# A change to a kernel

A Trainium2 kernel in Tile. Each change is traced through the code before it is run; then its result is given, and at the end why.

## The inputs

From the reference program:

~~~python
D_MODEL = 1024
BATCH = 1
SEQ = 1024
DEPTH = 2
GRID_W = 64
CTX_LEN = 256
EPS = 1e-6
N_MOD = 6
RET_HEADS = 4
RET_DK = 128
RET_DV = 128
RET_CHUNK = 128
ROPE_BASE = 10000.0
FNET_GROUPS = 4
FNET_CH = 128
DN_HEADS = 4
DN_DK = 128
DN_DV = 128
DN_CHUNK = 64
DN_CONV = 3
SGU_GROUPS = 4
SGU_CH = 128
SGU_CHUNK = 128
MOE_GROUPS = 4
MOE_EXP_PER_GROUP = 8
MOE_EXPERTS = MOE_GROUPS * MOE_EXP_PER_GROUP
MOE_TOP_K = 2
MOE_HIDDEN = 512
MOE_BLOCK = 128
RET_QK = RET_HEADS * RET_DK
RET_V = RET_HEADS * RET_DV
FNET_W = FNET_GROUPS * FNET_CH
E_K = RET_QK
E_V = 2 * RET_QK
E_G = 2 * RET_QK + RET_V
E_F = 2 * RET_QK + 2 * RET_V
EVEN_IN = E_F + FNET_W
EVEN_MIX = RET_V + FNET_W
DN_QK = DN_HEADS * DN_DK
DN_V = DN_HEADS * DN_DV
SGU_W = SGU_GROUPS * SGU_CH
O_K = DN_QK
O_V = 2 * DN_QK
O_Z = 2 * DN_QK + DN_V
O_A = O_Z + DN_V
O_U = O_A + 4 * DN_HEADS
O_S = O_U + SGU_W
ODD_IN = O_S + SGU_W
ODD_MIX = DN_V + SGU_W
kernel_name = 'hybrid_prefix_diffusion_block'
F32 = jnp.float32
~~~

The reference program's inputs, by name, type and shape:

~~~text
x: float32 [1, 1024, 1024]
c: float32 [1, 1024]
ctx: float32 [1, 256, 1024]
c_ctx: float32 [1024]
norm1_w: float32 [2, 1024]
norm2_w: float32 [2, 1024]
ada_w: float32 [2, 1024, 6144]
ada_b: float32 [2, 6144]
even_w_in: float32 [1, 1024, 2560]
ret_decay_logit: float32 [1, 2, 4]
ret_gn_w: float32 [1, 512]
even_w_out: float32 [1, 1024, 1024]
odd_w_in: float32 [1, 1024, 3088]
dn_conv_w: float32 [1, 3, 1536]
dn_a_log: float32 [1, 2, 4]
dn_dt_bias: float32 [1, 2, 4]
dn_norm_w: float32 [1, 128]
sgu_w: float32 [1, 4, 128, 128]
sgu_b: float32 [1, 4, 128]
odd_w_out: float32 [1, 1024, 1024]
router_g_w: float32 [2, 1024, 4]
router_g_b: float32 [2, 4]
router_e_w: float32 [2, 1024, 32]
router_e_b: float32 [2, 32]
moe_w_gate: float32 [2, 32, 1024, 512]
moe_w_up: float32 [2, 32, 1024, 512]
moe_w_down: float32 [2, 32, 512, 1024]
final_norm_w: float32 [1024]
~~~

## The kernel

This version passes the check below. Parts that the changes do not touch are left out, as marked.

~~~python
import math
from contextlib import ExitStack
import numpy as np
import concourse.bass as bass
import concourse.tile as tile
from concourse import mybir
F32 = mybir.dt.float32
F32R = mybir.dt.float32r
BF16 = mybir.dt.bfloat16
F16 = mybir.dt.float16
I32 = mybir.dt.int32
AF = mybir.ActivationFunctionType
OP = mybir.AluOpType
AX = mybir.AxisListType
PSUM = bass.MemoryType.PSUM
DRAM = bass.MemoryType.DRAM
P = 128
D = 1024
KD = D // P
NCTX = 256
NLAT = 1024
NTOK = NCTX + NLAT
# ... lines 23 to 29 stand in the diff
    inv = np.power(np.float32(10000.0), -(np.arange(32, dtype=np.float32)) / np.float32(32)).astype(np.float32)
    row = (t // 64).astype(np.float32)
    col = (t % 64).astype(np.float32)
    ang = np.concatenate([row[:, None] * inv, col[:, None] * inv], -1).astype(np.float32).astype(np.float64)
    cs, sn = np.cos(ang).T.astype(np.float32), np.sin(ang).T.astype(np.float32)
    c["rope_c"] = np.concatenate([cs, cs], 0)
    c["rope_s"] = np.concatenate([sn, -sn], 0)
    k = np.arange(128)
    th = 2 * np.pi * ((k[:, None] * k[None, :]) % 128) / 128
    nrm = 2.0 ** -8.5
    c["ch_cs"] = (np.concatenate([np.cos(th), -np.sin(th)], 1) * nrm).astype(np.float32)
    p = (np.arange(8)[:, None] + 8 * np.arange(128)[None, :])
    th = 2 * np.pi * ((k[:, None, None] * p[None]) % 1024) / 1024
    c["tok_cs"] = np.stack([np.cos(th), np.sin(th)], 2).astype(np.float32).reshape(128, -1)
    p = (np.arange(2)[:, None] + 2 * np.arange(128)[None, :])
    th = 2 * np.pi * ((k[:, None, None] * p[None]) % 256) / 256
    c["tokc_cs"] = (2 * np.stack([np.cos(th), np.sin(th)], 2)).astype(np.float32).reshape(128, -1)
    c["ident"] = np.eye(128, dtype=np.float32)
    i = np.arange(128)
    c["dist"] = np.abs(i[:, None] - i[None, :]).astype(np.float32)
    c["pos"] = np.stack([127.0 - i, i, np.zeros(128), np.zeros(128)], 1).astype(np.float32)
    c["row1"] = np.tile(np.concatenate([i + 1.0, 128.0 - i])[None], (128, 1)).astype(np.float32)
    c["tri_s"] = (i[:, None] < i[None, :]).astype(np.float32)
    c["tri_ui"] = (i[:, None] <= i[None, :]).astype(np.float32)
    c["tri_li"] = (i[:, None] >= i[None, :]).astype(np.float32)
    mk = []
    for l in range(7):
        b = 1 << l
        blk = (i[:, None] // (2 * b)) == (i[None, :] // (2 * b))
        odd = (i // b) % 2 == 1
        low = blk & odd[:, None] & ~odd[None, :]
        if l == 0:
            mk += [(np.eye(128) - low) / 4096, (np.eye(128) - low.T) / 4096]
        else:
            mk += [(np.eye(128) - low)[:, ~odd] / 4096, (np.eye(128) - low.T)[:, odd] / 4096]
    c["lvl"] = np.concatenate(mk, 1).astype(np.float32)
    c["far"] = np.concatenate([np.where(i[:, None] <= i[None, :], 0.0, -1e30), np.where(i[:, None] >= i[None, :], 0.0, -1e30)], 1).astype(np.float32)
    c["desc"] = np.tile((8.0 - np.arange(8))[None], (128, 1)).astype(np.float32)
    c["iota"] = np.tile(np.arange(128)[None], (128, 1)).astype(np.float32)
    tv = [list(range(10)), [n - 2 for n in ORDER1] + [0, 0]]
    c["tokv"] = np.concatenate([2.0 * (np.array(x)[None] * 128 + i[:, None]) + 1 for x in tv], 1).astype(np.float32)
    return c
CONSTS = host_consts()
class InOrder:
    def __init__(self, emit, engine):
        self.emit, self.engine, self.last = emit, engine, None
    def __getattr__(self, name):
        def call(*a, **k):
            r = getattr(self.engine, name)(*a, **k)
            if self.last is not None:
                self.emit.after(r, self.last)
            self.last = r
            return r
        return call
class Ordered:
    def __init__(self, emit, nc):
        self.tensor, self.vector, self.scalar = [InOrder(emit, e) for e in (nc.tensor, nc.vector, nc.scalar)]
        self.gpsimd, self.sync = nc.gpsimd, nc.sync
class Emit:
    def __init__(self, tc, t, out, dbg=None):
        self.tc, self.nc, self.t, self.out = tc, tc.nc, t, out
        self.dbg = dbg or {}
    def copy_act(self, out, in_, scale=1.0):
        self.nc.scalar.activation(out, in_, AF.Copy, scale=scale)
    def rsqrt(self, pool, x, n, name, scale=1.0, eps=EPS):
        v = self.nc.vector
        xe = pool.tile([P, n], F32, name=name + "_x", tag=name + "_x")
        xh = pool.tile([P, n], F32, name=name + "_h", tag=name + "_h")
        y = pool.tile([P, n], F32, name=name + "_y", tag=name + "_y")
        s = pool.tile([P, n], F32, name=name + "_s", tag=name + "_s")
        si = pool.tile([P, n], I32, name=name + "_i", tag=name + "_i")
        v.tensor_scalar(out=xe, in0=x, scalar1=scale, scalar2=eps, op0=OP.mult, op1=OP.add)
        v.tensor_scalar(out=xh, in0=xe, scalar1=-0.5, scalar2=None, op0=OP.mult)
        v.tensor_scalar(out=si, in0=xe.bitcast(I32), scalar1=1, scalar2=None, op0=OP.logical_shift_right)
        v.tensor_scalar(out=y.bitcast(I32), in0=si, scalar1=-1.0, scalar2=float(0x5F3759DF), op0=OP.mult, op1=OP.add)
        for _ in range(3):
            v.tensor_tensor(out=s, in0=y, in1=y, op=OP.mult)
            v.tensor_tensor(out=s, in0=s, in1=xh, op=OP.mult)
            v.scalar_tensor_tensor(out=y, in0=s, scalar=1.5, in1=y, op0=OP.add, op1=OP.mult)
        return y
    def after(self, inst, other):
        self.tc.add_manual_dep(inst.ins, other.ins.name, mybir.DependencyInfo(mybir.DependencyClass.NoSync, mybir.DependencyReason.DATA), reason="order")
    def split(self, pool, raw, shape, name, after=None):
# ... lines 113 to 336 left out
    def inproj0(self, st, hT, W, wsp, sg, ps, bg, pool):
# ... lines 338 to 358 left out
        for u, (s, b) in enumerate(units):
            what, ch = seq[s]
            t0, n = BLKS[b]
            if b == 0:
                if what == "k" and ch == 0:
# ... lines 364 to 367 left out
                if what == "q" and ch == 0:
                    ret = self.ret_begin(ps)
                if ch % 2 == 0:
                    pieces = self.wpiece(wsp, W, cols[what] + ch * P)
                w[s] = next(pieces)
                if what == "f":
# ... lines 374 to 378 left out
            if what == "f":
                nc.scalar.activation(ft[ch][:, t0:t0 + n], acc[:, 0:n], AF.Copy)
            else:
                self.evac0(what, ch, b, t0, n, acc, sg, rope)
# ... lines 383 to 393 left out
    def evac0(self, what, ch, b, t0, n, acc, sg, rope):
        nc = self.nc
        e = sg.tile([P, 512], F32, name="e", tag="e")
        dst = {"q": self.qT_d, "k": self.kT_d, "g": self.gT_d}[what]
        if what in "qk" and b > 0:
# ... lines 399 to 404 left out
        else:
            nc.scalar.activation(e[:, 0:n], acc[:, 0:n], AF.Silu if what == "g" else AF.Copy)
# ... lines 407 to 722 left out
    def route_part(self, ps, a, n, tag):
# ... lines 724 to 789 left out
        Bs = [sm(P) for _ in range(2 if n == 1 else 3)]
# ... lines 791 to 897 left out
    def moe(self, layer, t0, tail=None):
# ... lines 899 to 905 left out
        with ExitStack() as st:
# ... lines 907 to 989 left out
            def first(e):
                ahead(10)
                w = [have.pop(0) for _ in range(6)]
# ... lines 993 to 1004 left out
            for e in range(32):
                nxt = first(e + 1) if e < 31 else None
                if e > 0:
                    next(over, 0)
# ... lines 1009 to 1062 left out
    def layer1(self):
# ... lines 1064 to 1081 left out
        with ExitStack() as s1:
# ... lines 1083 to 1107 left out
            self.wo.update(self.load_wout(None, t["odd_w_out"][0], self.wsc, (3, 2), wo_at))
            mm, hh = self.mm, {}
            for i in range(10):
                if 0 < i < 8:
                    while self.steps < 7 + i // 2:
                        next(self.chain)
                    mm[i] = self.dn_out(self.co, ps, ORDER1[i])
                if 0 < i < 9:
                    hh[i - 1] = self.outproj(1, wk, ps, ORDER1[i - 1], *mm.pop(i - 1), self.wo)
                if i > 1:
                    self.router(1, wk, ps, i - 2, *hh.pop(i - 2))
                    if i - 2 in (2, 5, 7):
                        self.route_part(ps, *{2: (0, 3, "c0"), 5: (3, 3, "c0"), 7: (6, 2, "c1")}[i - 2])
            ckst.close()
    def delta_chain(self, ck, ps):
        S = [ck.tile([P, 4, P], F32, name=f"S{d}", bufs=1) for d in range(2)]
        self.OF = {}
        o0, o1 = list(range(10)), [1, 0] + list(range(9, 1, -1))
        for j in range(10):
            self.steps = j
            gens = [self.dn_chunk(ck, ps, o[j], d, S[d], j) for d, o in enumerate((o0, o1))]
            while gens:
                gens = [g for g in gens if next(g, 0) is None]
                if gens:
                    yield
            self.steps = j + 1
            yield
    def combine(self, wk, i):
        nc = self.nc
        v = nc.vector
        x = wk.tile([P, D], F32, name="x", tag="x", bufs=3)
        y = wk.tile([P, 2, D], F32, name="y2", tag="y2")
        r0 = i * P
        nc.sync.dma_start(y, self.y2_d[2 * r0:2 * r0 + 2 * P, :].rearrange("(p k) d -> p k d", k=2))
        if i in (0, 2):
            self.G2 = self.bcast(wk, self.mod_row(0, 1 if i < 2 else 0, 5), "G2")
        nc.sync.dma_start(x, self.x1_d[r0:r0 + P, :])
        (v if i == 0 else nc.gpsimd).tensor_tensor(out=y[:, 0], in0=y[:, 0], in1=y[:, 1], op=OP.add)
        v.tensor_tensor(out=y[:, 0], in0=y[:, 0], in1=self.G2, op=OP.mult)
        v.tensor_tensor(out=x, in0=x, in1=y[:, 0], op=OP.add)
        if i >= 2:
            nc.gpsimd.dma_start(self.x2_d[r0:r0 + P, :], x)
        ss = wk.tile([P, 1], F32, name="ss", tag="ss")
        xn = wk.tile([P, D], F32, name="xn", tag="xn", bufs=3)
        nc.scalar.activation(xn, x, AF.Square, accum_out=ss)
        r = self.rsqrt(wk, ss, 1, "nr", scale=1.0 / D)
        nc.scalar.activation(xn, x, AF.Copy, scale=r)
        return xn
    def inproj_s(self, sg, ps, i, hT):
        nc = self.nc
        v = nc.vector
        b, o = self.place(i)
        if i == 1:
            acc = ps.tile([P, 512], F32, name="acc", tag="acc", bufs=3)
            w = self.ws[1]
            for k in range(KD):
                self.mm3(acc[0:16, 0:256], w[0][:, k, 248:264], w[1][:, k, 248:264], hT[0][0][:, k, :], hT[0][1][:, k, :], k == 0, k == KD - 1)
            ac = sg.tile([16, 256], F32, name="ac", tag="e")
            nc.scalar.activation(ac, acc[0:16, 0:256], AF.Copy)
            tp = ps.tile([P, 2, 16], F32, name="tp", tag="tp", bufs=2)
            for j in range(2):
                self.nc.tensor.transpose(tp[:, j, :], ac[:, j * P:(j + 1) * P], self.ident[0:16, 0:16])
            v.tensor_copy(self.abt[:, 0:2, :], tp)
        if i < 2:
            return
        s = sg.tile([P, 512], F32, name="s", tag="e")
        for half, w in enumerate(self.ws):
            acc = ps.tile([P, 512], F32, name="acc", tag="acc", bufs=3)
            for k in range(KD):
                self.mm3(acc[:, 0:264], hT[b][0][:, k, o:o + P], hT[b][1][:, k, o:o + P], w[0][:, k, :], w[1][:, k, :], k == 0, k == KD - 1)
            n = 264 if half == 0 else 248
            nc.scalar.activation(s[:, half * 264:half * 264 + n], acc[:, 0:n], AF.Gelu)
            if half:
                v.tensor_copy(self.abt[:, i, :], acc[:, 248:264])
        nc.gpsimd.dma_start(self.s_d[i * P:(i + 1) * P, :], s)
        s6 = sg.tile([P, 4, 6], F32, name="s6", tag="s6")
        for g in range(4):
            v.bn_stats(out=s6[:, g, :], in_=s[:, g * P:(g + 1) * P])
            v.bn_aggr(out=self.smv[:, i - 2, g, :], in_=s6[:, g, :])
    def sgu(self, sg, ps, i, wsT, sb):
        nc = self.nc
        v = nc.vector
        s = self.flat(sg, self.s_d[i * P:(i + 1) * P, :], "e")
        for _ in range(6):
            yield
        for g in range(4):
            v.tensor_scalar(out=s[:, g, :], in0=s[:, g, :], scalar1=self.smv[:, i - 2, g, 0:1], scalar2=self.smv[:, i - 2, g, 1:2], op0=OP.subtract, op1=OP.mult)
        yield
        tp = ps.tile([P, 4, P], F32, name="tp", tag="tp", bufs=2)
        for g in range(4):
            self.nc.tensor.matmul(tp[:, g, :], lhsT=s[:, g, :], rhs=wsT[:, g, :], start=True, stop=True)
        v.tensor_tensor(out=s, in0=tp, in1=sb, op=OP.add)
        nc.gpsimd.dma_start(self.gsT_d.rearrange("(g p) t -> p g t", p=P)[:, :, i * P:(i + 1) * P], s)
        for _ in range(5):
            yield
    def inproj1(self, hT, raw, cp, sg, ps, pool, h0st, ckst, wo_at):
        tc, nc, t = self.tc, self.nc, self.t
        v = nc.vector
        W = t["odd_w_in"][0]
        cw = cp.tile([P, 12, 3], F32, name="cw")
        for j in range(3):
            nc.sync.dma_start(cw[:, :, j], t["dn_conv_w"][0, j:j + 1, :].rearrange("a (b p) -> p (a b)", p=P))
        pst, gst = ExitStack(), ExitStack()
        nw = self.cst.tile([P, 1], F32, name="dnw")
        nc.sync.dma_start(nw, t["dn_norm_w"].rearrange("a p -> p a"))
        self.wo, self.wsc = {}, [nw] * 4 + [None] * 4
        gp = self.sp = pool(gst, name="gp", bufs=1)
        dp = pool(gst, name="dp", bufs=3)
        wsT = cp.tile([P, 4, P], F32, name="wsT")
        sb = cp.tile([P, 4, P], F32, name="sb")
        nc.sync.dma_start(sb, t["sgu_b"].rearrange("a g p -> a (g p)").to_broadcast([P, 512]).rearrange("q (g p) -> q g p", g=4))
        order = (0, 1, 9, 2, 8, 3, 7, 4, 6, 5)
        nc = self.nc = Ordered(self, nc)
        v = nc.vector
        now, live = [0], []
        def start(g, every=1):
            live.append((g, every, now[0]))
# ... lines 1225 to 1231 stand in the diff
            yield from self.dn_gates(gp, ps)
            var = gp.tile([P, 32], F32, name="var")
            v.tensor_copy(var.rearrange("p (i g) -> p i g", g=4), self.smv[:, :, :, 1])
            r = self.rsqrt(gp, var, 32, "sr")
            v.tensor_copy(self.smv[:, :, :, 1], r.rearrange("p (i g) -> p i g", g=4))
            for i in range(0, 10, 3):
                yield from self.dn_decay(dp, order[i:i + 3])
        def preps():
            g = [self.dn_prep(pp, ps, n, 8 if i else 2) for i, n in enumerate(order)]
            k = 0
            while g:
                for x in [x for i, x in enumerate(g[:3]) if k >= 11 * (i + 10 - len(g)) - (6 if i + 10 - len(g) else 0)]:
                    if next(x, 0) == 0:
                        g.remove(x)
                k += 1
                yield
        def sgus():
            for n in range(2, 10):
                yield from self.sgu(sg, ps, n, wsT, sb)
        def piece(s):
            c0 = (512, 1024, 0, 1536, 2064)[s // 4] + s % 4 * P
            r = raw.tile([P, KD, P], F32, name="raw1", tag="raw1")
            nc.sync.dma_start(r, W[:, c0:c0 + P].rearrange("(k p) c -> p k c", p=P))
            w[s] = self.wring.tile([P, 2112], F32R, name="wr", tag="raw")[:, 0:2048].rearrange("p (s k c) -> p s k c", s=2, k=KD)
            for _ in range(4):
                yield
            nc.scalar.activation(w[s][:, 0], r, AF.Copy)
            yield
            for k in (0, 4):
                v.tensor_tensor(out=w[s][:, 1, k:k + 4], in0=r[:, k:k + 4], in1=w[s][:, 0, k:k + 4].bitcast(F32), op=OP.subtract)
                yield
        w = {}
        names = [(what, ch) for what in "kvqzu" for ch in range(4)]
        units = [(s, b) for s in range(18) for b in range(3) if b or s < 8] + [(s, b) for b in (1, 2) for s in (18, 19)]
        for s in range(2):
            for _ in piece(s):
                pass
        gate = gates()
        start(gate)
        for s, b in units:
            if s + 2 not in w and s + 2 < 20:
                start(piece(s + 2))
            what, ch = names[s]
            conv = {"k": 4, "v": 8, "q": 0}.get(what)
            if (what, ch, b) == ("v", 0, 0):
                for _ in gate:
                    pass
                gst.close()
                pp = self.sp = pool(pst, name="pp1", bufs=1)
# ... lines 1281 to 1287 stand in the diff
                self.chain = self.delta_chain(ck, ps)
            if (what, ch, b) == ("z", CHAIN0, 1):
                for _ in prep:
                    pass
                pst.close()
# ... lines 1293 to 1298 stand in the diff
                self.mm3(acc[:, 0:n], w[s][:, 0, k, :], w[s][:, 1, k, :], hT[b][0][:, k, :], hT[b][1][:, k, :], k == 0, k == KD - 1)
                if k in ((2, 5, 7) if b == 0 else (1, 2, 3, 5, 6, 7)):
                    beat()
            if conv is None:
                e = sg.tile([P, 512], F32, name="e", tag="e")
                nc.scalar.activation(e, acc, AF.Silu if what == "z" else AF.Gelu)
                nc.gpsimd.dma_start((self.zT_d if what == "z" else self.uT_d)[ch * P:(ch + 1) * P, t0:t0 + n], e)
            else:
                start(self.conv1(sg, ps, what, ch, b, n, conv, cw, acc))
            if s == 19:
                self.wo.update(self.load_wout(None, t["odd_w_out"][0], self.wsc, [(1,), (0,)][b - 1], wo_at))
            if s == 18 and b == 2:
                self.mm = {0: self.dn_out(self.co, ps, ORDER1[0])}
        self.nc = tc.nc
    def conv1(self, sg, ps, what, ch, b, n, conv, cw, acc):
        nc = self.nc
        v = nc.vector
        L = NCTX if b == 0 else NLAT
        if b < 2:
            self.xr = sg.tile([P, NLAT + 2], F32, name="xr", tag="xr")
            v.memset(self.xr[:, 0:1], 0.0)
            v.memset(self.xr[:, L + 1:L + 2], 0.0)
        xr = self.xr
        o = 1 + (512 if b == 2 else 0)
        nc.scalar.activation(xr[:, o:o + n], acc[:, 0:n], AF.Copy)
        if b == 1:
            return
        yield
        y = sg.tile([P, NLAT], F32, name="cy", tag="cy")[:, 0:L]
        c = conv + ch
        nc.scalar.activation(y, xr[:, 1:L + 1], AF.Copy, scale=cw[:, c, 1:2])
        yield
        v.scalar_tensor_tensor(out=y, in0=xr[:, 0:L], scalar=cw[:, c, 0:1], in1=y, op0=OP.mult, op1=OP.add)
        yield
# ... lines 1333 to 1339 stand in the diff
            for j in range(0, L // P, 4):
                m = min(4, L // P - j)
                tp = ps.tile([P, 4, P], F32, name="tp", tag="tp", bufs=2)
                for q in range(m):
                    nc.tensor.transpose(tp[:, q, :], yt[:, j + q, :], self.ident)
                nc.scalar.activation(yt[:, j:j + m], tp[:, 0:m], AF.Copy)
                yield
            nc.gpsimd.dma_start(self.v_d[g0:g0 + L, ch * P:(ch + 1) * P].rearrange("(m p) c -> p m c", p=P), yt)
# ... lines 1348 to 1354 stand in the diff
            nc.tensor.matmul(p[:, m:m + 1], lhsT=xr[:, m * P:(m + 1) * P], rhs=self.one, start=True, stop=True)
        s = self.rq if what == "q" else self.rk1
        n0 = 0 if what == "q" else g0 // P
        v.tensor_copy(s[:, n0:n0 + L // P, ch], p[:, 0:L // P])
        if ch == 3:
            yield
            f = s[:, n0:n0 + L // P].rearrange("p m h -> p (m h)")
            v.tensor_copy(f, self.rsqrt(self.sp, f, L // 32, f"qr{b}"))
    def gate_weights(self, sg, ps, wsT):
        nc = self.nc
        wsr = sg.tile([P, 4, P], F32, name="e", tag="e")
        nc.sync.dma_start(wsr, self.t["sgu_w"][0].rearrange("g p q -> p g q"))
        yield
        yield
        yield
        yield
        tp = ps.tile([P, 4, P], F32, name="tp", tag="tp", bufs=2)
        for g in range(4):
            self.nc.tensor.transpose(tp[:, g, :], wsr[:, g, :], self.ident)
        nc.scalar.activation(wsT, tp, AF.Copy)
    def dn_gates(self, gp, ps):
        nc, t = self.nc, self.t
        v = nc.vector
        rt = self.rt
        al = gp.tile([P, 8], F32, name="al")
        dt = gp.tile([P, 8], F32, name="dtb")
        nc.sync.dma_start(al, t["dn_a_log"].rearrange("a d h -> a (d h)").to_broadcast([P, 8]))
        nc.sync.dma_start(dt, t["dn_dt_bias"].rearrange("a d h -> a (d h)").to_broadcast([P, 8]))
        tri = gp.tile([P, 3, P], F32, name="tri3")
        nc.sync.dma_start(tri[:, 0], t["k_tri_ui"])
        nc.sync.dma_start(tri[:, 1], t["k_tri_li"])
        v.memset(tri[:, 2], 1.0)
        self.far = gp.tile([P, 2, P], F32, name="far")
        nc.sync.dma_start(self.far, t["k_far"].rearrange("p (d c) -> p d c", d=2))
        def T(name, pool=gp):
            return pool.tile([P, 10, 8], F32, name=name)
        x, u, gl = T("gx_"), T("gu_"), T("gl_")
        self.beta, self.G, self.eg, self.et, self.el, self.neg = [T(n, rt) for n in ("dbeta", "dG", "deg", "det", "del", "dneg")]
        bc = lambda a: a[:, None, :].to_broadcast([P, 10, 8])
        nc.scalar.activation(al, al, AF.Exp)
        v.tensor_scalar(out=al, in0=al, scalar1=-1.0, scalar2=None, op0=OP.mult)
        v.tensor_tensor(out=x, in0=self.abt[:, :, 0:8], in1=bc(dt), op=OP.add)
        v.scalar_tensor_tensor(out=u, in0=x, scalar=-1.0, in1=x, op0=OP.mult, op1=OP.max)
        nc.scalar.activation(u, u, AF.Exp, scale=-1.0)
        nc.scalar.activation(self.beta, self.abt[:, :, 8:16], AF.Exp, scale=-1.0)
        nc.scalar.activation(u, u, AF.Ln, bias=1.0)
        v.tensor_scalar(out=x, in0=x, scalar1=0.0, scalar2=None, op0=OP.max)
        v.tensor_tensor(out=x, in0=x, in1=u, op=OP.add)
        v.tensor_tensor(out=gl, in0=x, in1=bc(al), op=OP.mult)
        v.tensor_scalar(out=self.beta, in0=self.beta, scalar1=1.0, scalar2=None, op0=OP.add)
        v.reciprocal(self.beta, self.beta)
        for _ in range(6):
            yield
        g = ps.tile([P, 2, 10, 8], F32, name="gps", tag="tp", bufs=2)
        for d in range(2):
            self.nc.tensor.matmul(g[:, 0, :, 4 * d:4 * d + 4], lhsT=tri[:, d], rhs=gl[:, :, 4 * d:4 * d + 4], start=True, stop=True)
        self.nc.tensor.matmul(g[:, 1], lhsT=tri[:, 2], rhs=gl, start=True, stop=True)
        v.tensor_copy(self.G, g[:, 0])
        nc.scalar.activation(self.eg, g[:, 0], AF.Exp)
        nc.scalar.activation(self.el, g[:, 1], AF.Exp)
        v.tensor_tensor(out=x, in0=g[:, 1], in1=self.G, op=OP.subtract)
        nc.scalar.activation(self.et, x, AF.Exp)
        v.tensor_scalar(out=self.neg, in0=self.eg, scalar1=-1.0, scalar2=None, op0=OP.mult)
        yield
        yield
        tp = ps.tile([80, P], F32, name="gtp", tag="tp", bufs=2)
        self.nc.tensor.transpose(tp, self.G.rearrange("p a b -> p (a b)"), self.ident)
        rw = gp.tile([80, P], F32, name="rw_")
        v.tensor_copy(rw, tp)
        nc.gpsimd.dma_start(self.row_d, rw)
        yield
    def dn_decay(self, dp, chunks):
        nc = self.nc
        gs = []
        for n in chunks:
            g = dp.tile([P, 8, P], F32, name="dec", tag="dec")
            src = self.row_d[n * 8:n * 8 + 8, :].rearrange("(a r) c -> a (r c)", a=1)
            nc.sync.dma_start(g.rearrange("p h c -> p (h c)"), src.to_broadcast([P, 1024]))
            gs.append(g)
        for _ in range(5):
# ... lines 1435 to 1442 left out
        for _ in range(3):
# ... lines 1444 to 1460 left out
    def dn_prep(self, pp, ps, n, lead):
# ... lines 1462 to 1471 left out
        for _ in range(lead):
# ... lines 1473 to 1688 left out
~~~

## The check

Each version is built for the chip and then run in the instruction-level simulator with its race detector on. The run must end, and the outputs must be finite and agree with the reference within bounds. A version can fail by a data race, a semaphore race, a deadlock, NaN or inf, wrong values, a read of memory that it has not written, or a refusal by the build. The simulator fills memory that was never written with NaN and refuses most reads of bytes that still belong to an earlier tile. Tile gives a tile its slot at its first write; tiles of one tag take their slots in the order in which the code first writes them, while other ready work may be reordered; a deadlock over slots is found when the kernel is built. The race detector takes semaphore waits and drains, with what follows from them, as order. Queue order serves between TensorE's matmuls and transposes, except in the row-tile case below; on another engine it does not order a compute instruction's write after an earlier compute instruction's read, whatever the distance. It also counts as data races, when nothing orders them, two engines on one PSUM bank and 32-partition quadrant, reads included; two matmuls from different row tiles of one tiling mode into one bank and quadrant; and two Pool instructions in which different Q7 cores both read or both write the same 16 partitions, the cores being counted from each operand's start partition. A wait on an engine's compute instruction covers its earlier compute instructions. Most reads of SBUF or PSUM bytes last written under another tensor's name are refused, padding included.

## Change 1, to the kernel above

~~~diff
--- before.py
+++ after.py
@@ -23,7 +23,7 @@
 EPS = 1e-6
 BLKS = [(0, 256), (256, 512), (768, 512)]
 ORDER1 = [5, 6, 4, 7, 3, 8, 2, 9]
-CHAIN0, CHAIN = 1, 3
+CHAIN0, CHAIN = 1, 2.7
 def host_consts():
     c = {}
     t = np.arange(NLAT)
@@ -1225,7 +1225,8 @@
         def beat():
             now[0] += 1
             for x in list(live):
-                if (now[0] - x[2]) % x[1] == 0 and next(x[0], 0) == 0:
+                n = now[0] - x[2]
+                if int(n / x[1]) > int((n - 1) / x[1]) and next(x[0], 0) == 0:
                     live.remove(x)
         def gates():
             yield from self.gate_weights(sg, ps, wsT)
@@ -1281,7 +1282,6 @@
                 self.dn_prep_begin(pp, sg)
                 prep = preps()
                 live.insert(0, (prep, 1, now[0]))
-                start(sgus())
             if (what, ch, b) == ("q", 0, 1):
                 h0st.close()
                 ck = pool(ckst, name="ck", bufs=2, side="right")
@@ -1293,6 +1293,7 @@
                 self.ofp = pool(ckst, name="of", bufs=1, side="right")
                 self.co = pool(ckst, name="co", bufs=1, side="right")
                 start(self.chain, CHAIN)
+                start(sgus())
             t0, n = BLKS[b]
             acc = ps.tile([P, 512], F32, name="acc", tag="acc", bufs=3)
             for k in range(KD):
@@ -1333,7 +1334,8 @@
         v.scalar_tensor_tensor(out=y, in0=xr[:, 2:L + 2], scalar=cw[:, c, 2:3], in1=y, op0=OP.mult, op1=OP.add)
         yield
         nc.scalar.activation(y, y, AF.Silu)
-        yield
+        for _ in range(3 if what == "v" else 1):
+            yield
         g0 = 0 if b == 0 else NCTX
         if what == "v":
             yt = y.rearrange("p (m c) -> p m c", c=P)
@@ -1348,7 +1350,7 @@
             return
         nc.gpsimd.dma_start((self.kT_d if what == "k" else self.qT_d)[ch * P:(ch + 1) * P, g0:g0 + L], y)
         nc.scalar.activation(xr[:, 0:L], y, AF.Square)
-        for _ in range(6 if what == "k" else 2):
+        for _ in range(6 if what == "k" else 3):
             yield
         p = ps.tile([P, 8], F32, name="qn", tag="tp", bufs=2)
         for m in range(L // P):
~~~

### Trace

1. The hunks.
 - `CHAIN0, CHAIN = 1, 2.7`: the interval of the delta chain, formerly 3.
 - `beat()`: the modulo becomes a floor comparison of `n / x[1]`, for every generator in `live`.
 - At `("v", 0, 0)`, `start(sgus())` goes away.
 - At `("z", CHAIN0, 1)`, `start(sgus())` comes after `start(self.chain, CHAIN)`. It touches `gsT_d`, tag "e" and the PSUM tag "tp".
 - `conv1`: the v path yields 3 times after Silu instead of once.
 - `conv1`: the q path yields 3 times instead of 2 before tag "tp" is taken for `qn`.

2. Does the new `beat()` skip or double a step at interval 1? With `x[1]` = 1, n = 1 gives 1 > 0, n = 2 gives 2 > 1, n = 84 gives 84 > 83. That is one `next` per beat, as before. At 2.7, n = 1 and 2 give 0, n = 3 gives 1 > 0, n = 6 gives 2 > 1. At n = 27 the quotient lies at 10 or just under, which moves a step by a beat at most. The values are host Python and reach no instruction. No fault here.

3. Does the chain get far enough for `self.mm = {0: self.dn_out(self.co, ps, ORDER1[0])}`? That line stands at the end of unit (18, 2). The chain now steps more often: 78 beats give int(78 / 2.7) = 28 steps, where interval 3 gave 26. The demand for chunk 5 is therefore met no later than before. What stays undone is driven by `while self.steps < 7 + i // 2: next(self.chain)` in `layer1`. The chain thus has a drain outside the loop.

4. Do the longer waits in `conv1` leave a conv unfinished? For v with b = 2 there are four yields up to the second `scalar_tensor_tensor`, one more after it counted within them, then Silu and 3, then one per group of four chunks (L // P = 8, so 2). The store is reached on about the tenth `next`. Many units follow (7, 2), so it runs. For q, channel 3 starts after (11, 2). Units (12, 1) and (12, 2) give 12 beats before `for _ in prep`. The yields before the final `rsqrt` are 4, 1, 3 and 1, and it comes on the tenth `next` or sooner. It is met. Whether `dn_prep` reads `v_d` or `rq` earlier than that lies in lines left out, and is not judged.

5. Does `sgus()` still finish? This generator has to be counted. `sgu` yields 6 times after the load of `s_d`, once after the `tensor_scalar` loop, and 5 times after the store to `gsT_d`: 12 in all. `for n in range(2, 10)` makes 8 calls, so 96 yields, and the store of call m (from 0) is issued on `next` number 12m + 8.

6. The beats that remain from the new start. `names` puts z at s = 12 to 15, so ("z", 1, 1) is unit (13, 1). From there `units` holds s = 13, 14, 15, 16, 17 with b = 1, 2, which is 10 units. Then come (18, 1), (19, 1), (18, 2), (19, 2). That makes 14 units. Each has b > 0 and beats at k in (1, 2, 3, 5, 6, 7), six times. The start precedes the k loop of (13, 1), so that unit counts in full: 14 * 6 = 84 beats, hence 84 calls of `next`.

7. By hand: first trip, beat 1 loads `s_d` for n = 2 and beat 8 stores its columns. Middle trip, n = 5 loads on beat 37 and stores on beat 44. Call n = 8 loads on beat 73, stores on beat 80, and beat 84 stops at its last yield. Call n = 9 would begin on beat 85 and store on beat 92. Neither beat exists.

8. Does anything drain the rest? `gate` and `prep` are kept by name and drained with `for _ in gate` and `for _ in prep`. `sgus()` is bound to no name; only `live`, local to `inproj1`, holds it. After the last unit comes `self.nc = tc.nc`, with no loop over `live`. `layer1` can call only `next(self.chain)`. With the old start at unit (4, 0) there were far more than 96 beats, so the passing code had no need of a drain.

9. Consequence: `gsT_d` columns 1152 to 1279 are never written by `nc.gpsimd.dma_start(self.gsT_d...)`. `ORDER1` ends with 9, and `dn_out`/`outproj` run on it at i = 7 and 8. The line that reads `gsT_d` is left out, but the gated half of the mixture for chunk 9 has no other printed source.

10. Weighing: the loss of chunk 9 is arithmetic and holds on every schedule. The other hunks close. The forecast is a read of `gsT_d` bytes that were never written; since the simulator fills those with NaN, the same fault could be reported as NaN instead, and as wrong values only if the buffer held older data.

Verdict before the run: it reads memory that it has not written, or goes out of bounds (chance of passing: 4 in 100).

### Result

The version produced NaN or inf.

~~~text
NonfiniteError: gsT1_d_12441 has 65536 nan elements, 100%
~~~

## Trying a fix

Steps 5 to 9 found it. The 65536 NaN elements of gsT1_d_12441 are 512 rows by 128 tokens, one chunk: n = 9, whose store needs beat 92 of 84. The generator needs a name and a drain before inproj1 ends.

~~~diff
--- before.py
+++ after.py
@@ -1294,5 +1294,6 @@
                 self.co = pool(ckst, name="co", bufs=1, side="right")
                 start(self.chain, CHAIN)
-                start(sgus())
+                sgate = sgus()
+                start(sgate)
             t0, n = BLKS[b]
             acc = ps.tile([P, 512], F32, name="acc", tag="acc", bufs=3)
@@ -1311,4 +1312,6 @@
             if s == 18 and b == 2:
                 self.mm = {0: self.dn_out(self.co, ps, ORDER1[0])}
+        for _ in sgate:
+            pass
         self.nc = tc.nc
     def conv1(self, sg, ps, what, ch, b, n, conv, cw, acc):
~~~

The drain issues the load, matmuls and store for n = 9 while sg and ps are in use and self.nc is still Ordered. It takes one more tile of tag tp, of two slots, and that could be tight, though the beats already mix sgus and the chain. Chunk 9 is then stored before layer1 reads it. A fault hidden behind the NaN remains a smaller risk. Chance of passing: 87 in 100.

The patched version passed the check.

The pass confirms that the missing store for n = 9 was the fault; the patched version was not run on a chip. The patch cures it and keeps every hunk of the change. It gives up the pacing of chunk 9, whose steps are now issued together after the last unit. Fewer yields in `sgu` would be another place to mend. That `layer1` reads the chunk rests on left-out lines. No hunk was tested alone.

## Why change 1 failed

A generator in `live` does only the work that the beats left to it pay for, unless something runs it to its end afterwards. The rule comes from the code's own count and from the check, which fills unwritten memory with NaN.

The passing kernel had the same yields, but its earlier start left 60 + 60 + 84 = 204 beats, where the last store needs 92. A chip would be harmed too, because no instruction writes those columns before use.

The trace in hindsight. The forecast had the right cause: never-written `gsT_d` columns. The report came as NaN, the alternative that step 10 named, not as a refused read.

Steps 5 to 8 decided it; recounted, 12 yields, 14 units, 84 beats and stores on 80 and 92 all hold. The "far more than 96 beats" of step 8 is 204. The tenth `next` for both v and q in step 4 holds, as do 28 and 26 in step 3.

Step 3 leans on `dn_out`, and step 9 on the reader of `gsT_d`, both left out. The patched version keeps the longer `conv1` waits and the 2.7 interval, so its pass agrees with steps 2 to 4. The trace named no second fault, and none showed.

To carry over. When a generator stepped by a beat counter is started later, is given more yields or is stepped less often, count the beats left against the yields before its last store, and look for a drain after the loop.
